# A change to a kernel

A Trainium2 kernel in Tile for eight cores. Each change is traced through the code before it is run; then its result is given, and at the end why.

## The inputs

From the reference program:

~~~python
D_MODEL = 1024
BATCH = 1
SEQ = 1024
DEPTH = 2
HEAD_DIM = 64
GRID_W = 64
NA_HEADS = 4
SW_HEADS = 6
SW_KV_HEADS = 2
AX_HEADS = 6
AX_KV_HEADS = 2
MIX_WIDTH = (NA_HEADS + SW_HEADS + AX_HEADS) * HEAD_DIM
NA_WIN_ROWS = 8
NA_WIN_COLS = 16
SW_RADIUS = 128
BLOCK = 128
T5_BUCKETS = 32
T5_MAX_DIST = 128
ROPE_THETA = 10000.0
FFN_HIDDEN = ((8 * D_MODEL + 3 * 256 - 1) // (3 * 256)) * 256
IN_SPLITS = (NA_HEADS * HEAD_DIM, NA_HEADS * HEAD_DIM, NA_HEADS * HEAD_DIM,
             SW_HEADS * HEAD_DIM, SW_KV_HEADS * HEAD_DIM, SW_KV_HEADS * HEAD_DIM,
             AX_HEADS * HEAD_DIM, AX_KV_HEADS * HEAD_DIM, AX_KV_HEADS * HEAD_DIM)
IN_WIDTH = sum(IN_SPLITS)
GROUP_WIDTHS = (NA_HEADS * HEAD_DIM, SW_HEADS * HEAD_DIM, AX_HEADS * HEAD_DIM)
EPS = 1e-6
NEG_INF = -1e30
kernel_name = "hybrid_parallel_heads_encoder"
_drawn_inputs = setup_float32
def setup_float32(seed: int = 0) -> dict:
    key = jax.random.key(0)
    ks = jax.random.split(key, 18)
    D = D_MODEL
    L = DEPTH
    F = FFN_HIDDEN
    def nrm(k, shape, scale):
        return jax.random.normal(k, shape, jnp.float32) * scale
    return {
        "x": nrm(ks[0], (BATCH, SEQ, D), 1.0),
        "c": nrm(ks[1], (BATCH, D), 1.0),
        "w_mod": nrm(ks[2], (L, D, 6 * D), 0.5 * D ** -0.5),
        "b_mod": nrm(ks[3], (L, 6 * D), 0.01),
        "g_attn": 1.0 + nrm(ks[4], (L, D), 0.01),
        "w_in": nrm(ks[5], (L, D, IN_WIDTH), D ** -0.5),
        "rpb_na": nrm(ks[6], (L, NA_HEADS, 2 * NA_WIN_ROWS - 1, 2 * NA_WIN_COLS - 1), 0.1),
        "sink_sw": nrm(ks[7], (L, SW_HEADS), 0.5),
        "t5_table": nrm(ks[8], (T5_BUCKETS, SW_HEADS), 0.1),
        "gq_ax": 1.0 + nrm(ks[9], (L, HEAD_DIM), 0.01),
        "gk_ax": 1.0 + nrm(ks[10], (L, HEAD_DIM), 0.01),
        "g_group": 1.0 + nrm(ks[11], (L, MIX_WIDTH), 0.01),
        "w_o": nrm(ks[12], (L, MIX_WIDTH, D), MIX_WIDTH ** -0.5),
        "g_ffn": 1.0 + nrm(ks[13], (L, D), 0.01),
        "w_gu": nrm(ks[14], (L, D, 2 * F), D ** -0.5),
        "w_down": nrm(ks[15], (L, F, D), F ** -0.5),
        "g_final": 1.0 + nrm(ks[16], (D,), 0.01),
    }
def setup_float32(seed=0):
    import zlib
    import numpy as np
    out = dict(_drawn_inputs(seed))
    spreads = {}
    factors = {'g_attn': 8.0,
     'rpb_na': 6.647,
     'sink_sw': 8.0,
     't5_table': 7.348,
     'gq_ax': 8.0,
     'gk_ax': 8.0,
     'g_group': 8.0,
     'g_ffn': 8.0,
     'g_final': 5.791}
    for name, (base, spread) in spreads.items():
        noise = np.random.default_rng([zlib.crc32(name.encode()), seed]).standard_normal(out[name].shape)
        drawn = base * np.exp(spread * noise) if base else spread * noise
        out[name] = __import__('jax').numpy.asarray(drawn.astype(out[name].dtype))
    for name, factor in factors.items():
        out[name] = (out[name] * factor).astype(out[name].dtype)
    return out
def setup_inputs():
    return {k: jnp.asarray(v).astype(jnp.bfloat16) for k, v in setup_float32(0).items()}
~~~

## The kernel

This version passes the check below. Parts that the changes do not touch are left out, as marked.

~~~python
import math
import numpy as np
import concourse.bass as bass
from concourse import mybir
from concourse import replica_groups as rg
from concourse.libnrt import PhysicalAddress
from concourse.expressions import smax, smin
F16 = mybir.dt.float16
BF = mybir.dt.bfloat16
F32 = mybir.dt.float32
I32 = mybir.dt.int32
ACT = mybir.ActivationFunctionType
ALU = mybir.AluOpType
AXL = mybir.AxisListType
NEG = -1e30
WINDOW = 1700000
EPS = 1e-6
GROUPS = [list(range(8))]
CORES = ("core_a", "core_b", "hbm")
P = 128
def input_shard_spec():
    return {
        "x": (None, CORES, None),
        "c": (None, CORES),
        "w_mod": (None, CORES, None),
    }
def _t5_onehot():
    rel = np.arange(383, -384, -1)
    n = np.abs(rel)
    nf = np.maximum(n, 8).astype(np.float32)
    large = 8 + (np.log(nf / np.float32(8)) / np.float32(math.log(16.0)) * np.float32(8)).astype(np.int32)
    for edge, val in ((16, 10), (32, 12), (64, 14), (128, 16)):
        large[n == edge] = val
    large = np.minimum(large, 15)
    bucket = (rel > 0) * 16 + np.where(n < 8, n, large)
    oh = np.zeros((33, 768), np.float32)
    for i, r in enumerate(rel):
        oh[bucket[i] if abs(r) <= 128 else 32, i] = 1.0
    return oh
def _na_mask():
    m = np.full((8, P, 10, 64), NEG, np.float32)
    for c in range(8):
        s = min(max(c - 2, 0), 3)
        for q in range(P):
            r, cq = 2 * c + q // 64, q % 64
            rs = min(max(r - 4, 0), 8)
            cs = min(max(cq - 8, 0), 48)
            m[c, q, rs - 2 * s : rs - 2 * s + 8, cs : cs + 16] = 0.0
    return m.reshape(8 * P, 640)
def _rope():
    t = np.arange(1024)
    freqs = (10000.0 ** (-np.arange(0, 32, 2, dtype=np.float32) / 32)).astype(np.float32)
    out = np.zeros((1024, 2, 2, 2, 16), np.float32)
    for a, pos in enumerate((t // 64, t % 64)):
        ang = pos.astype(np.float32)[:, None] * freqs
        out[:, 0, a, 0] = out[:, 0, a, 1] = np.cos(ang)
        out[:, 1, a, 0] = -np.sin(ang)
        out[:, 1, a, 1] = np.sin(ang)
    return out.reshape(1024, 128)
def kernel(tc, ins, outs):
    nc = tc.nc
    import ml_dtypes
    out = outs[0]
    pid = nc.gpsimd.partition_id()
    sel = np.zeros((P, P + 16), np.float32)
    for p in range(P):
        sel[p, p] = 1.0
        sel[p, P + p % 16] = 1.0
    c_id = nc.inline_tensor(sel, name="k_ident")
    c_rope = nc.inline_tensor(_rope(), name="k_rope")
    c_mask = nc.inline_tensor(_na_mask().astype(ml_dtypes.bfloat16), name="k_namask")
    c_oh = nc.inline_tensor(_t5_onehot().astype(ml_dtypes.bfloat16), name="k_t5oh")
    d_sw = nc.dram_tensor("d_sw", [6, 768], BF)
    d_na = nc.dram_tensor("d_na", [8, 1280], BF)
    from contextlib import ExitStack
    with ExitStack() as es:
        cst = es.enter_context(tc.sbuf_pool(name="cst", bufs=1))
        wp = es.enter_context(tc.sbuf_pool(name="wp", bufs=10))
        act = es.enter_context(tc.sbuf_pool(name="act", bufs=1))
        sm = es.enter_context(tc.sbuf_pool(name="sm", bufs=2))
        pp = es.enter_context(tc.sbuf_pool(name="pp", bufs=4))
        pTp = es.enter_context(tc.sbuf_pool(name="pTp", bufs=3))
        s1 = es.enter_context(tc.sbuf_pool(name="s1", bufs=1))
        psS = es.enter_context(tc.psum_pool(name="psS", bufs=2))
        psT = es.enter_context(tc.psum_pool(name="psT", bufs=2))
        psO = es.enter_context(tc.psum_pool(name="psO", bufs=2))
        sync_dep = mybir.DependencyInfo(mybir.DependencyClass.Sync, mybir.DependencyReason.DATA)
        stream = []
        def wdma(out_, in_, after=None):
            n = out_.nbytes()
            if n > 800000:
                h = out_.shape[1] // 2
                wdma(out_[:, 0:h], in_[:, 0:h], after)
                return wdma(out_[:, h:], in_[:, h:], after)
            d = nc.sync.dma_start(out=out_, in_=in_)
            if after is not None:
                tc.add_manual_dep(d.ins, after.ins.name, sync_dep, reason="the send goes first")
            flight = n
            for prev, pn in reversed(stream):
                flight += pn
                if flight > WINDOW:
                    tc.add_manual_dep(d.ins, prev.ins.name, sync_dep, reason="weight window")
# ... lines 103 to 106 left out
        def behind(ins, *prev):
            for p_ in prev:
                tc.add_manual_dep(ins.ins, p_.ins.name, no_sync, reason="issue order")
            return ins
        ccol = cst.tile([P, 1], BF, name="ccol")
        nc.scalar.dma_start(out=ccol[:], in_=ins["c"][:, :].rearrange("o p -> p o"))
        idsel = cst.tile([P, P + 16], F32, name="idsel")
        nc.sync.dma_start(out=idsel[:], in_=c_id[:, :])
        identf = idsel[:, 0:P]
        self_ = idsel[:, P : P + 16]
        warm = cst.tile([P, 512], BF, name="warm")
        nc.vector.memset(warm[:], 0.0)
        def warmup(n, *after, sync=None, tag="S"):
            ps = (psS if tag == "S" else psT).tile([P, 512], F32, name="ps_warm", tag=tag)
            for i in range(n):
                m = nc.tensor.matmul(ps[:], lhsT=warm[:, 0:128], rhs=warm[:], start=True, stop=True)
                behind(m, *after)
                if sync is not None and i == 0:
                    tc.add_manual_dep(m.ins, sync.ins.name, sync_dep, reason="warm up later")
            return m
        wm0 = wp.tile([P, 4096], BF, name="wm0", tag="w")
        wdma(wm0[:, 0:2048], ins["w_mod"][0, :, 0:2048])
        xb = cst.tile([P, 1024], BF, name="xb")
        wdma(xb[:], ins["x"][0, :, :])
        cond = cst.tile([P, 1], F32, name="cond")
        junk0 = cst.tile([P, 1], F32, name="junk0")
        table0 = nc.scalar.activation(junk0[:], warm[:, 0:1], ACT.Silu)
        rows = cst.tile([48, P], BF, name="rows")
        brows = cst.tile([96, P], BF, name="brows")
        row_loads = [nc.scalar.dma_start(out=brows[:], in_=ins["b_mod"][:, :].rearrange("l (k p) -> (l k) p", p=P))]
        for i, nm in enumerate(("g_attn", "g_ffn", "g_group")):
            row_loads.append(
                nc.scalar.dma_start(
                    out=rows[16 * i : 16 * i + 16, :], in_=ins[nm][:, :].rearrange("l (k p) -> (l k) p", p=P)
                )
            )
        behind(row_loads[0], table0)
        silu0 = nc.scalar.activation(cond[:], ccol[:], ACT.Silu)
        cond2 = cst.tile([P, 2], F16, name="cond2")
        nc.vector.tensor_copy(cond2[:, 0:1], cond[:])
        cond_ready = nc.vector.tensor_tensor(cond2[:, 1:2], cond[:], cond2[:, 0:1], op=ALU.subtract)
        setup = wp.tile([P, 4096], BF, name="setup", tag="w")
        oh = setup[0:33, 0:768]
        nc.sync.dma_start(out=oh, in_=c_oh[:, :])
        rp = setup[0:8, 1536:2001]
        nc.sync.dma_start(out=rp, in_=ins["rpb_na"][:, :, :, :].rearrange("l h a c -> (l h) (a c)"))
        rope = cst.tile([P, 2, 64], F32, name="rope")
        nc.gpsimd.dma_start(out=rope[:].rearrange("p a b -> p (a b)"), in_=c_rope[bass.ds(pid * P, P), :])
        gqk = cst.tile([P, 2, 2, 64], BF, name="gqk")
        nc.gpsimd.dma_start(out=gqk[:, 1, :, :], in_=ins["gk_ax"][:, :].partition_broadcast(P))
        t5 = cst.tile([33, 6], BF, name="t5")
        nc.vector.memset(t5[:], NEG)
        behind(nc.scalar.dma_start(out=t5[0:32, :], in_=ins["t5_table"][:, :]), silu0)
        nc.gpsimd.dma_start(out=gqk[:, 0, :, :], in_=ins["gq_ax"][:, :].partition_broadcast(P))
        def load_win(l):
            w = ins["w_in"]
            ch = []
            for spans in (((1152, 1408), (1792, 2048)), ((1408, 1792),), ((256, 768),), ((768, 1152),), ((0, 256),)):
                t = wp.tile([P, 8, sum(b - a for a, b in spans)], BF, name="w_in", tag="w")
                o = 0
                for a, b in spans:
                    wdma(t[:, :, o : o + b - a], w[l, :, a:b].rearrange("(k p) n -> p k n", p=P))
                    o += b - a
                ch.append(t)
            return ch
        def load_wo(l, after):
            ch = []
            for i in range(2):
                t = wp.tile([P, 8, 512], BF, name="w_o", tag="w")
                wdma(t[:], ins["w_o"][l, :, 512 * i : 512 * i + 512].rearrange("(k p) n -> p k n", p=P), after)
                ch.append(t)
            return ch
        def load_gu(l, j):
            t = wp.tile([P, 8, 2, 256], BF, name="w_gu", tag="w")
            for i in range(2):
                wdma(
                    t[:, :, i, :],
                    ins["w_gu"][l, :, 2816 * i + 256 * j : 2816 * i + 256 * j + 256].rearrange("(k p) n -> p k n", p=P),
                )
            return t
        def load_down(l, j):
            n = min(4, 22 - 4 * j)
            t = wp.tile([P, 4, 1024], BF, name="w_dn", tag="w")
            wdma(
                t[:, 0:n, :], ins["w_down"][l, 512 * j : 512 * j + 128 * n, :].rearrange("(k p) n -> p k n", p=P)
            )
            return t
        ident = cst.tile([P, P], F16, name="ident")
        nc.vector.tensor_copy(ident[:], identf)
        identb = cst.tile([P, P], BF, name="identb")
        nc.vector.tensor_copy(identb[:], identf)
        mhalf = cst.tile([P, 8], F32, name="mhalf")
        nc.vector.memset(mhalf[:], -0.5)
        x = act.tile([P, 1024], F32, name="x")
        modcol = cst.tile([P, 96], F32, name="modcol")
        gemvs, evacs, evacs_act = [], [], []
        def gemv(wts, after=None, read_after=()):
            ps = psO.tile([P, 512], F32, name="ps_gemv", tag="O")
            o = 0
            for wt, n in wts:
                for b in range(n):
                    m = nc.tensor.matmul(
                        ps[:, o : o + 2], lhsT=wt[:, 128 * b : 128 * b + 128], rhs=cond2[:], start=True, stop=True
                    )
                    if after is not None and b == 0:
                        behind(m, after)
                    o += 2
            n = o // 2
            part = s1.tile([P, 80], F32, name="part")
            v = ps[:, 0:o].rearrange("p (n two) -> p n two", two=2)
            hi = s1.tile([P, 80], F32, name="part_hi")
            h_ = nc.vector.tensor_copy(hi[:, 0:n], v[:, :, 0])
            if after is not None:
                behind(h_, *(read_after or (evacs[-1],)))
            nc.vector.tensor_tensor(part[:, 0:n], hi[:, 0:n], v[:, :, 1], op=ALU.add)
            return part
        sends, tfs = [], []
        def gather_parts(part, ng):
            send = cst.tile([16, ng, P], F32, name=f"msend{ng}")
            for a in range(0, ng, 4):
                n = min(4, ng - a)
                pt = psT.tile([P, 512], F32, name="ps_tf", tag="T")
# ... lines 229 to 237 left out
            return send, cst.tile([P, ng, P], F32, name=f"mrecv{ng}")
        folds, affs = [], []
        def fold(recv, ng, dst, after=None, summed_after=()):
            ps = psT.tile([P, 512], F32, name="ps_fold", tag="T")
            for g in range(ng):
                folds.append(
                    nc.tensor.matmul(
                        ps[:, 16 * g : 16 * g + 16], lhsT=recv[:, g, :], rhs=self_, start=True, stop=True
                    )
                )
                if after is not None:
                    behind(folds[-1], after)
            end = dst + 16 * ng
            behind(
                nc.vector.tensor_tensor(modcol[:, dst:end], ps[:, 0 : 16 * ng], bcols[:, dst:end], op=ALU.add),
                *summed_after,
            )
        aff = cst.tile([P, 2, 2, 8], F32, name="aff")
        def make_aff(l, f):
            sc = 48 * l + 24 * f + 8
            affs.append(
                nc.vector.scalar_tensor_tensor(
                    out=aff[:, l, f, :],
                    in0=modcol[:, sc : sc + 8],
                    scalar=1.0,
                    in1=gcols[:, 16 * f + 8 * l : 16 * f + 8 * l + 8],
                    op0=ALU.add,
                    op1=ALU.mult,
                )
            )
        warmup(9)
        part = gemv([(wm0, 16)])
        send0, recv0 = gather_parts(part, 1)
        ps = psT.tile([P, 1024], BF, name="ps_t", tag="T")
        tr_a = nc.tensor.transpose(ps[:, 0:48], rows[:], identb[0:48, 0:48])
        gcols = cst.tile([P, 48], F32, name="gcols")
        nc.vector.tensor_copy(gcols[:], ps[:, 0:48])
        ps = psT.tile([P, 1024], BF, name="ps_t", tag="T")
        tr_b = nc.tensor.transpose(ps[:, 0:96], brows[:], identb[0:96, 0:96])
        bcols = cst.tile([P, 96], F32, name="bcols")
        nc.vector.tensor_copy(bcols[:], ps[:, 0:96])
        behind(tr_a, tfs[0])
        behind(tr_b, tfs[0])
        with tc.collective(replica_groups=GROUPS, shared_outs=[recv0[:]], sems=1) as cc:
# ... lines 282 to 284 left out
            cc.wait_inc(cc.sems[0], inc, acquire=[recv0[:]])
        fold(recv0, 1, 0)
        make_aff(0, 0)
        warmup(13, tfs[0], tr_b)
        win0 = load_win(0)
        s_blk = smin(smax(pid - 2, 0), 3)
        w_blk = smin(smax(pid - 1, 0), 5)
        bsw = cst.tile([P, 6, 384], BF, name="bsw")
        mna = cst.tile([P, 640], BF, name="mna")
        bna = cst.tile([64, 2, 4, 704], BF, name="bna")
        def bias_vectors(after):
            swv = setup[0:6, 768:1536]
            for i, n in ((0, 512), (512, 256)):
                ps = psT.tile([P, 512], F32, name="ps_t5", tag="T")
# ... lines 299 to 310 left out
            )
            nc.scalar.dma_start(out=d_na[:, :], in_=rt_)
        def bias_tables(after):
            ld = nc.gpsimd.dma_start(
                out=bsw[:],
                in_=bass.AP(d_sw, 0, [[1, 128], [768, 6], [1, 640]])[
                    :, :, bass.ds((smin(pid, 1) + smax(pid - 6, 0)) * 128, 384)
                ],
            )
            behind(ld, after)
        def na_tables(after):
            ld = nc.gpsimd.dma_start(out=mna[:], in_=c_mask[bass.ds(pid * P, P), :])
            behind(ld, after)
            ld = nc.gpsimd.dma_start(
                out=bna[:].rearrange("p l h k -> p (l h) k"),
                in_=bass.AP(d_na, 1, [[1, 64], [1280, 8], [1, 1216]])[
                    :, :, bass.ds((smin(pid, 2) + smax(pid - 5, 0)) * 128, 704)
                ],
            )
            return behind(ld, after)
        sinkb = cst.tile([P, 2, 6], BF, name="sinkb")
        nsink = cst.tile([P, 2, 6], F32, name="nsink")
        sinkf = cst.tile([P, 2, 6], F32, name="sinkf")
        gfin = cst.tile([P, 1024], BF, name="gfin")
        gfrow = cst.tile([8, P], BF, name="gfrow")
        def sinks(after):
            behind(nc.vector.tensor_scalar(nsink[:], sinkb[:], -1.0, None, op0=ALU.mult), after)
            behind(nc.vector.tensor_copy(sinkf[:], sinkb[:]), after)
        parted = sends[0]
        rt = cst.tile([P, 2, 2, 2, 64], F32, name="rt")
        for i in (1, 0):
            scale = 0.125 if i == 0 else 1.0
            g4 = gqk[:, i, :, :].rearrange("p l (a h c) -> p (l a) h c", a=2, h=2)
            for cs in range(2):
                t4 = rope[:, cs, :].rearrange("p (a h c) -> p a h c", a=2, h=2)
                for l in range(2):
                    o4 = rt[:, l, i, cs, :].rearrange("p (a h c) -> p a h c", a=2, h=2)
                    if cs == 0:
                        behind(
                            nc.vector.scalar_tensor_tensor(
                                out=rt[:, l, i, cs, :], in0=rope[:, cs, :], scalar=scale, in1=gqk[:, i, l, :],
                                op0=ALU.mult, op1=ALU.mult,
                            ),
                            parted,
                        )
                        continue
                    for h in range(2):
                        behind(
                            nc.vector.scalar_tensor_tensor(
# ... lines 360 to 363 left out
                        )
        pows, hts = [], []
        sqh = cst.tile([P, 6, 65], F32, name="sqh")
        nc.vector.memset(sqh[:, :, 64:65], EPS)
        outg = {n: cst.tile([P, n + 1], F32, name=f"outg{n}") for n in (256, 384)}
        for n, o in outg.items():
            nc.vector.memset(o[:, n : n + 1], (EPS * n) ** 0.5)
        def rstd_of(ms, n, tag):
            r = sm.tile([P, 8], F32, name="r" + tag)
            pows.append(nc.gpsimd.tensor_tensor(r[:, 0:n], ms, mhalf[:, 0:n], op=ALU.pow))
            return r
        def row_rstd(src):
            ss = sm.tile([P, 2], F32, name="ssx")
            for i in range(2):
                junk = sm.tile([P, 512], BF, name="junk")
                nc.scalar.activation(junk[:], src[:, 512 * i : 512 * i + 512], ACT.Square, scale=1.0 / 32.0, accum_out=ss[:, i : i + 1])
            t = sm.tile([P, 1], F32, name="sst")
            nc.vector.tensor_scalar(t[:], ss[:, 0:1], ss[:, 1:2], EPS, op0=ALU.add, op1=ALU.add)
            return rstd_of(t[:], 1, "x")
        def modulated(l, f, src):
            r = row_rstd(src)
            hT = s1.tile([P, 8, P], F16, name="hT")
            for i in range(2):
                xr = sm.tile([P, 512], F16, name="xr")
                nc.vector.tensor_scalar(xr[:], src[:, 512 * i : 512 * i + 512], r[:, 0:1], None, op0=ALU.mult)
                pt = psT.tile([P, 4, P], F16, name="ps_h", tag="T")
                for k in range(4):
                    tr(pt[:, k, :], xr[:, 128 * k : 128 * k + 128])
                for k in range(4):
                    a = aff[:, l, f, 4 * i + k : 4 * i + k + 1]
                    b = modcol[:, 48 * l + 24 * f + 4 * i + k : 48 * l + 24 * f + 4 * i + k + 1]
                    if i == 0:
                        nc.scalar.activation(hT[:, 4 * i + k, :], pt[:, k, :], ACT.Identity, bias=b, scale=a)
                    else:
                        hts.append(
                            nc.vector.tensor_scalar(hT[:, 4 * i + k, :], pt[:, k, :], a, b, op0=ALU.mult, op1=ALU.add)
                        )
            return hT
        ORDER = (0, 4, 1, 5, 2, 6, 3, 7)
        def proj(ps, hT, w, after=None):
            for k in ORDER:
                m = nc.tensor.matmul(ps, lhsT=hT[:, k, :], rhs=w[:, k, :], start=(k == 0), stop=(k == 7))
                if after is not None:
                    behind(m, after)
            return m
        def norm_rope(l, i, src, nh, dst, eng=nc.vector, sums_after=(), scale_after=()):
            n = nh * 64
            def heads(t):
                return t.rearrange("p (r g) d -> p r g d", g=2) if len(src.shape) == 4 else t
            nc.scalar.activation(heads(sqh[:, 0:nh, 0:64]), src, ACT.Square, scale=0.125)
            ss = sm.tile([P, 8], F32, name="rss")
# ... lines 415 to 418 left out
            qn = s1.tile([P, 256], F32, name="rqn")
# ... lines 420 to 422 left out
            )
            behind(scaled, *scale_after)
            t1 = s1.tile([P, 256], F32, name="rt1")
            eng.tensor_tensor(
                t1[:, 0:n].rearrange("p (h d) -> p h d", d=64),
                qn[:, 0:n].rearrange("p (h d) -> p h d", d=64),
                rt[:, l, i, 0, :].unsqueeze(1).broadcast_to([P, nh, 64]),
                op=ALU.mult,
            )
            t2 = s1.tile([P, 256], F32, name="rt2")
            t5_ = t2[:, 0:n].rearrange("p (h a s c) -> p h a s c", a=2, s=2, c=16)
            q6 = qn[:, 0:n].rearrange("p (h a s c) -> p h a s c", a=2, s=2, c=16)
            s4 = rt[:, l, i, 1, :].rearrange("p (a s c) -> p a s c", a=2, s=2)
            for s in range(2):
                eng.tensor_tensor(
                    t5_[:, :, :, s, :], q6[:, :, :, 1 - s, :],
                    s4[:, :, s, :].unsqueeze(1).broadcast_to([P, nh, 2, 16]), op=ALU.mult,
                )
            return eng.tensor_tensor(dst, t1[:, 0:n], t2[:, 0:n], op=ALU.add)
        def tr(dst, src):
            return nc.tensor.transpose(dst, src, ident[:])
        gate = cst.tile([P, 4, 1024], F16, name="gate")
        bgate = cst.tile([16, 4, P], BF, name="bgate")
        def second_bias():
            nc.scalar.dma_start(out=gfrow[:], in_=ins["g_final"].rearrange("(j d) -> j d", d=P))
            nc.scalar.dma_start(out=sinkb[:], in_=ins["sink_sw"][:, :].partition_broadcast(P))
            for i in range(4):
                nc.scalar.dma_start(
                    out=bgate[:, i, :],
                    in_=ins["b_mod"][i // 2, 2048 * (1 + i % 2) : 2048 * (2 + i % 2)].rearrange("(j d) -> j d", d=P),
                )
        def second_load(after):
            wma = wp.tile([P, 4096], BF, name="wma", tag="w")
            wdma(wma[:], ins["w_mod"][0, :, 2048:6144])
            return [(wma, 32)]
        def third_load():
            wmb = wp.tile([P, 4096], BF, name="wmb", tag="w")
            wdma(wmb[:], ins["w_mod"][1, :, 0:4096])
            wmc = wp.tile([P, 4096], BF, name="wmc", tag="w")
            wdma(wmc[:, 0:2048], ins["w_mod"][1, :, 4096:6144])
            return [(wmb, 32), (wmc, 16)]
        def exchanged(part, ng):
            msend, mrecv = gather_parts(part, ng)
            with tc.collective(replica_groups=GROUPS, shared_outs=[mrecv[:]], sems=1) as cc:
                inc = cc.remote_dma_broadcast_einops(
                    mrecv[:], msend[:], remote_sem=cc.sems[0], repeat="R j g d -> S (R j) g d"
                )
                cc.wait_inc(cc.sems[0], inc, acquire=[mrecv[:]])
            return mrecv
        def gate_rows(recv, first, i, tag="O"):
            rowsum = cst.tile([16, 2, P], F16, name=f"rowsum{i}")
            ps = (psO if tag == "O" else psT).tile([P, 512], F32, name="ps_rows", tag=tag)
            nc.tensor.matmul(
                ps[0:16, 0:256], lhsT=self_, rhs=recv[:, first : first + 2, :].rearrange("p g d -> p (g d)"),
                start=True, stop=True,
            )
            nc.vector.tensor_tensor(
                rowsum[:].rearrange("p g d -> p (g d)"), ps[0:16, 0:256],
                bgate[:, 2 * i : 2 * i + 2, :].rearrange("p g d -> p (g d)"), op=ALU.add,
            )
            return rowsum
        def spread(dst, rows_, first, idn):
            n = rows_.shape[0]
            for i in range(2):
                pg = psO.tile([P, 512], F32, name="ps_gate", tag="O")
                for j in range(4):
                    r_ = first + 4 * i + j
                    nc.tensor.matmul(
                        pg[:, 128 * j : 128 * j + 128], lhsT=idn[0:n, r_ : r_ + 1].broadcast_to([n, P]),
                        rhs=rows_, start=True, stop=True,
                    )
                nc.scalar.copy(dst[:, 512 * i : 512 * i + 512], pg[:])
        pe_last = []
        def transposed(p, nb, on_act):
            pt = psT.tile([P, 8, P], F16, name="ps_pt", tag="T")
            for b in range(nb):
                last = tr(pt[:, b, :], p[:, 128 * b : 128 * b + 128])
            pe_last.append(last)
            pT = pTp.tile([P, 8, P], F16, name="pT")
            if on_act:
                e = nc.scalar.copy(pT[:, 0:nb, :], pt[:, 0:nb, :])
            else:
                e = nc.vector.tensor_scalar(
                    pT[:, 0:nb, :].bitcast(I32), pt[:, 0:nb, :].bitcast(I32), 0, None, op0=ALU.bitwise_or
                )
                (evacs_act if on_act else evacs).append(e)
            return pT
        yT = act.tile([P, 8, P], F16, name="yT")
        def finish_group(l, O, nh, den, blk0):
            n = nh * 64
            ri = sm.tile([P, 6], F32, name="ri")
            nc.vector.reciprocal(ri[:, 0:nh], den)
            o = outg[n]
            nc.vector.tensor_tensor(
                o[:, 0:n].rearrange("p (h d) -> p h d", d=64),
                O[:, 0:n].rearrange("p (h d) -> p h d", d=64),
                ri[:, 0:nh].unsqueeze(2).broadcast_to([P, nh, 64]),
                op=ALU.mult,
            )
            junk = sm.tile([P, 512], BF, name="junk")
            ss = sm.tile([P, 1], F32, name="ssg")
            nc.scalar.activation(junk[:, 0 : n + 1], o[:], ACT.Square, scale=n**-0.5, accum_out=ss[:])
            r = rstd_of(ss[:], 1, "g")
            y = sm.tile([P, 384], F16, name="yg")
            nc.vector.tensor_scalar(y[:, 0:n], o[:, 0:n], r[:, 0:1], None, op0=ALU.mult)
            return y
        def place_group(l, y, nh, blk0):
            nb = nh // 2
            pt = psT.tile([P, 8, P], F16, name="ps_pt", tag="T")
            for b in range(nb):
                tr(pt[:, b, :], y[:, 128 * b : 128 * b + 128])
            for b in range(nb):
                col = 32 + 8 * l + blk0 + b
                if nh == 6:
                    nc.scalar.mul(yT[:, blk0 + b, :], pt[:, b, :], gcols[:, col : col + 1])
                else:
                    nc.vector.tensor_scalar(
                        yT[:, blk0 + b, :], pt[:, b, :], gcols[:, col : col + 1], None, op0=ALU.mult
                    )
        def residual(ps, g, scale, src):
            tmp = s1.tile([P, 1024], F32, name="tmp", tag="tmp")
            for i in range(2):
                sl = slice(512 * i, 512 * i + 512)
                first = nc.vector.scalar_tensor_tensor(
                    out=tmp[:, sl], in0=ps[i][:], scalar=scale, in1=g[:, sl], op0=ALU.mult, op1=ALU.mult
                )
                if i == 1:
                    behind(first, done)
                done = nc.vector.tensor_tensor(x[:, sl], src[:, sl], tmp[:, sl], op=ALU.add)
            return done
        for l in range(2):
            win = win0 if l == 0 else load_win(1)
            hT = modulated(l, 0, xb if l == 0 else x)
            kv1 = s1.tile([P, 256], F16, name="kv1")
            kv2 = s1.tile([P, 768], F16, name="kv2")
            kt = s1.tile([P, 512], F16, name="kt")
            pA = psS.tile([P, 512], F32, name="ps_s", tag="S")
# ... lines 560 to 562 left out
            pt = psT.tile([P, 8, P], F16, name="ps_pt", tag="T")
            tr(pt[:, 0, :], kt[:, 0:128])
            nc.vector.tensor_copy(kv1[:, 0:128], pt[:, 0, :])
            every = act.tile([P, 8192], F16, name="every", tag="every")
            eax = every[:, 0:2048].rearrange("p (r f) -> p r f", r=8)
            eot = every[:, 2048:8192].rearrange("p (r f) -> p r f", r=8)
            with tc.collective(replica_groups=GROUPS, shared_outs=[every[:]], sems=2) as cc:
                incs = [cc.remote_dma_broadcast_einops(eax, kv1[:], remote_sem=cc.sems[0], repeat="R p f -> S p R f")]
                q = s1.tile([P, 1024], F16, name="q")
                pQ = psO.tile([P, 384], F32, name="ps_o", tag="O")
# ... lines 573 to 577 left out
                pB = psS.tile([P, 512], F32, name="ps_s", tag="S")
# ... lines 579 to 581 left out
                qT0 = s1.tile([P, 1, P], F16, name="qT0")
                pt = psT.tile([P, 8, P], F16, name="ps_pt", tag="T")
# ... lines 584 to 588 left out
                pt = psT.tile([P, 8, P], F16, name="ps_pt", tag="T")
# ... lines 590 to 599 left out
                pD = psO.tile([P, 384], F32, name="ps_o", tag="O")
                proj(pD[:], hT, win[3], last_b)
                pE = psT.tile([P, 256], F32, name="ps_e", tag="T")
# ... lines 603 to 605 left out
                for e_, sem, inc in zip((eax, eot), cc.sems, incs):
                    behind(cc.wait_inc(sem, inc, acquire=[e_]), pows[-1])
            qT1 = s1.tile([P, 2, P], F16, name="qT1")
            qT2 = s1.tile([P, 5, P], F16, name="qT2")
            def rest_of_q(kept):
                rest = norm_rope(
                    l, 0, qax[:, 1:3], 4, q[:, 128:384], nc.gpsimd, sums_after=(roped_q,), scale_after=(qT0_ready,)
                )
                pt = psT.tile([P, 8, P], F16, name="ps_pt", tag="T")
# ... lines 615 to 618 left out
                nc.scalar.mul(qsw, pD[:].rearrange("p (g r d) -> p g r d", g=2, r=3), 0.125)
                nc.scalar.mul(q[:, 768:1024], pE[:], 0.125)
                pt = psT.tile([P, 8, P], F16, name="ps_pt", tag="T")
                for r in range(5):
                    behind(tr(pt[:, r, :], q[:, 384 + 128 * r : 512 + 128 * r]), kept)
                nc.vector.tensor_copy(qT2[:], pt[:, 0:5, :])
                return rest
            def words(dst, src):
                return nc.gpsimd.tensor_copy(dst.bitcast(I32), src.bitcast(I32))
            def windows(after):
                ksw = s1.tile([P, 3, P], F16, name="ksw")
                first = words(ksw[:], eot[:, bass.ds(w_blk, 3), 0:128])
                behind(first, after)
                vsw = s1.tile([P, 3, P], F16, name="vsw")
                words(vsw[:], eot[:, bass.ds(w_blk, 3), 384:512])
                kna = s1.tile([P, 2, 5, P], F16, name="kna")
                for j in range(2):
                    words(
                        kna[:, j, :, :], eot[:, bass.ds(s_blk, 5), 128 + 128 * j : 256 + 128 * j]
                    )
                vna = s1.tile([P, 5, 256], F16, name="vna")
                last = words(vna[:], eot[:, bass.ds(s_blk, 5), 512:768])
                return ksw, vsw, kna, vna, last
            class G:
                pass
            def group(kind, nh, blk0):
                g_ = G()
                g_.kind, g_.nh, g_.blk0 = kind, nh, blk0
                g_.den = sm.tile([P, 6], F32, name="den" + kind)
                g_.nm = sm.tile([P, 6], F32, name="nm" + kind)
                g_.O = None
                return g_
            gax, gsw, gna = group("a", 6, 5), group("s", 6, 2), group("n", 4, 0)
            items = [(gax, 3 * g + r, r, g) for r in range(3) for g in range(2)]
            items += [(gsw, 3 * g + r, r, g) for r in range(3) for g in range(2)]
            items += [(gna, 2 * j + g, j, g) for j in range(2) for g in range(2)]
            def front(it):
                G_, h, r, g = it
                rows_ = slice(64 * g, 64 * g + 64)
                p = pp.tile([P, 1024], F16, name="p")
                nmh, rs = G_.nm[:, h : h + 1], G_.den[:, h : h + 1]
                if G_.kind == "a":
                    S = psS.tile([P, 1024], F32, name="ps_s", tag="S")
                    for i in range(2):
                        m = nc.tensor.matmul(
                            S[:, 512 * i : 512 * i + 512], lhsT=(qT0[rows_, 0, :] if r == 0 else qT1[rows_, r - 1, :]),
                            rhs=eax[rows_, 4 * i : 4 * i + 4, 0:128], start=True, stop=True,
                        )
                    qk.append(m)
# ... lines 668 to 670 left out
                sb = sm.tile([P, 640], F32, name="sb")
                if G_.kind == "s":
                    S = psS.tile([P, 512], F32, name="ps_s", tag="S")
                    n, bias_, lim = 384, bsw[:, h, ::-1], nsink[:, l, h : h + 1]
                    nc.tensor.matmul(S[:, 0:384], lhsT=qT2[rows_, r, :], rhs=ksw[rows_, :, :], start=True, stop=True)
                else:
                    S = psS.tile([P, 1024], F32, name="ps_s", tag="S")
                    n, bias_, lim = 640, mna[:], 3e38
                    for a, b in ((0, 4), (4, 5)):
                        for i in range(2):
                            nc.tensor.matmul(
                                S[64 * i : 64 * i + 64, 128 * a : 128 * b], lhsT=identb[0:64, 0:64],
                                rhs=bna[:, l, h, 64 * i + 640 - 128 * b : 64 * i + 640 - 128 * a][:, ::-1],
                                start=True, stop=False,
# ... lines 685 to 692 left out
            def middle(it, p, on_act):
                return transposed(p, {"a": 8, "s": 3, "n": 5}[it[0].kind], on_act)
            def back(it, pT):
                G_, h, r, g = it
                if G_.O is None:
                    G_.O = psO.tile([P, 512], F32, name="ps_o", tag="O")
                nb = {"a": 8, "s": 3, "n": 5}[G_.kind]
                for b in range(nb):
                    v = {
                        "a": lambda: eax[:, b, 128 + 64 * g : 192 + 64 * g],
                        "s": lambda: vsw[:, b, 64 * g : 64 * g + 64],
                        "n": lambda: vna[:, b, 64 * h : 64 * h + 64],
                    }[G_.kind]()
                    nc.tensor.matmul(
                        G_.O[:, 64 * h : 64 * h + 64], lhsT=pT[:, b, :], rhs=v, start=(b == 0), stop=(b == nb - 1)
                    )
            def finish(G_):
                if G_.kind == "s":
                    es_ = sm.tile([P, 6], F32, name="es")
                    nc.vector.tensor_tensor(es_[:], G_.nm[:], sinkf[:, l, :], op=ALU.add)
                    nc.scalar.activation(es_[:], es_[:], ACT.Exp)
                    nc.vector.tensor_tensor(G_.den[:], G_.den[:], es_[:], op=ALU.add)
                G_.y = finish_group(l, G_.O, G_.nh, G_.den[:, 0 : G_.nh], G_.blk0)
            exps, trs, todo, qk = {}, {}, {}, []
            for n_ in range(len(items) + 3):
                if n_ < len(items):
                    exps[n_] = front(items[n_])
                if n_ == 1:
                    kept = warmup(8, qk[-1], tag="T")
                    rest = rest_of_q(kept)
                    if l == 0:
                        bias_tables(rest)
                        rest = na_tables(rest)
                        wo = load_wo(0, rest)
                        mod_w1 = third_load()
                    ksw, vsw, kna, vna, win_copied = windows(rest)
                if n_ >= 3:
                    G_ = items[n_ - 3][0]
                    back(items[n_ - 3], trs.pop(n_ - 3))
                    if n_ - 2 == len(items) or items[n_ - 2][0] is not G_:
                        finish(G_)
                        todo[n_ + 3] = G_
                if 2 <= n_ < len(items) + 2:
                    it = items[n_ - 2]
                    trs[n_ - 2] = middle(it, exps.pop(n_ - 2), n_ in (3, 5, 9, 11, 13, 15, 17))
                if n_ in todo:
                    G_ = todo.pop(n_)
                    place_group(l, G_.y, G_.nh, G_.blk0)
                if n_ >= 3:
                    G_ = items[n_ - 3][0]
                    for _ in range(4):
                        nc.tensor.matmul(G_.O[:, 384:512], lhsT=warm[:, 0:128], rhs=warm[:, 0:128], start=True, stop=True)
                if l == 0 and n_ == 5:
                    sinks(evacs[-1])
                if l == 0 and n_ == 5:
                    mrecv = exchanged(gemv(mod_w, pe_last[-1]), 2)
                if l == 0 and n_ == 13:
                    rowsum0 = gate_rows(mrecv, 0, 0)
                    spread(gate[:, 0, :], rowsum0[:, 0, :], 0, ident)
            for G_ in todo.values():
                place_group(l, G_.y, G_.nh, G_.blk0)
            po = [psO.tile([P, 512], F32, name="ps_o", tag="O") for _ in range(2)]
            order = [(k, i) for k in (5, 6, 7, 2, 3, 4) for i in range(2)] + [(k, i) for i in range(2) for k in (0, 1)]
            for k, i in order:
                m = nc.tensor.matmul(
                    po[i][:], lhsT=yT[:, k, :], rhs=wo[i][:, k, :], start=(k == 5), stop=(k == 1),
                )
            warmup(5 if l == 0 else 17, m)
            added = residual(po, gate[:, 2 * l, :], 1.0, xb if l == 0 else x)
            if l == 0:
                fold(mrecv, 2, 16, m, (added,))
                make_aff(0, 1)
                part1 = gemv(mod_w1, folds[-1], (affs[-1],))
                warmup(7, folds[-1])
            hT = modulated(l, 1, x)
            if l == 1:
                full = act.tile([P, 8, 1024], BF, name="full", tag="every")
                behind(nc.gpsimd.memset(full[:, 1:8].bitcast(I32), 0), pows[-1])
            hhT = act.tile([P, 22, P], F16, name="hhT")
            for j in range(11):
                w = load_gu(l, j)
                ps = psS.tile([P, 512], F32, name="ps_s", tag="S")
                for k in ORDER:
                    nc.tensor.matmul(
                        ps[:], lhsT=hT[:, k, :], rhs=w[:, k, :, :].rearrange("p a n -> p (a n)"),
                        start=(k == 0), stop=(k == 7),
                    )
                sg = sm.tile([P, 256], F32, name="sg")
                nc.scalar.activation(sg[:], ps[:, 0:256], ACT.Silu)
                hh = sm.tile([P, 256], F16, name="hh")
                nc.vector.scalar_tensor_tensor(
                    out=hh[:], in0=sg[:], scalar=1.0 / 16.0, in1=ps[:, 256:512], op0=ALU.mult, op1=ALU.mult
                )
                pt = psT.tile([P, 8, P], F16, name="ps_pt", tag="T")
                for b in range(2):
                    tr(pt[:, b, :], hh[:, 128 * b : 128 * b + 128])
                nc.vector.tensor_copy(hhT[:, 2 * j : 2 * j + 2, :], pt[:, 0:2, :])
                if l == 0 and j == 1:
                    mrecv1 = exchanged(part1, 3)
                if l == 0 and j == 7:
                    fold(mrecv1, 3, 48)
                    make_aff(1, 0)
                    make_aff(1, 1)
                    rowsum1 = gate_rows(mrecv1, 1, 1, "T")
                    spread(gate[:, 2, :], rowsum1[:, 0, :], 0, ident)
                if l == 0 and j == 9:
                    spread(gate[:, 3, :], rowsum1[:, 1, :], 8, ident)
                if l == 0 and j == 3:
                    spread(gate[:, 1, :], rowsum0[:, 1, :], 8, ident)
                if l == 0 and j == 5:
                    spread(gfin, gfrow[:], 0, identb)
            pd = [psO.tile([P, 512], F32, name="ps_o", tag="O") for _ in range(2)]
            dn, prev = [], None
            for j in range(6):
                w = load_down(l, j)
                dn.append(w)
            order = [(f, i) for f in range(18) for i in range(2)] + [(f, i) for i in range(2) for f in range(18, 22)]
            for f, i in order:
                m = nc.tensor.matmul(
                    pd[i][:], lhsT=hhT[:, f, :], rhs=dn[f // 4][:, f % 4, 512 * i : 512 * i + 512],
                    start=(f == 0), stop=(f == 21),
                )
                if prev is not None:
                    behind(m, prev)
                prev = m if f >= 17 else None
            if l == 0:
                warmup(17, m)
            residual(pd, gate[:, 2 * l + 1, :], 16.0, x)
        r = row_rstd(x)
        yo = s1.tile([P, 1024], BF, name="yo", tag="tmp")
        halves = (slice(0, 512), slice(512, 1024))
        for h in halves:
            nc.vector.scalar_tensor_tensor(
                out=yo[:, h], in0=x[:, h], scalar=r[:, 0:1], in1=gfin[:, h], op0=ALU.mult, op1=ALU.mult
            )
        rows_out = out[0, :, :].rearrange("(r p) f -> p r f", r=8)
        with tc.collective(replica_groups=GROUPS, shared_outs=[full[:]], sems=2) as cc:
            for arm in tc.SwitchCoreId([mybir.EngineType.Pool], n=128):
                rank = arm.logical % 8
                phys = [rg.logical_to_physical_core_id(arm.logical - rank + r, arm.node_id_4) for r in range(8)]
                masks = [rg.get_dma_mask_from_physical(phys[r], phys[0]) for r in range(1, 8)]
                if rank == 0:
                    cc.wait_entry_barrier(synchronizes=[full[:]])
                    for h, sem in zip(halves, cc.sems):
                        cc.wait_inc(sem, sum(bin(m).count("1") for m in masks), acquire=[full[:, 1:8, h]])
                    continue
                dst = PhysicalAddress.from_phys(phys[0])
                for h, sem in zip(halves, cc.sems):
                    cc.remote_dma(
                        full[:, rank, h], yo[:, h], remote_sem=sem, pid=dst.pnc, routing_id=dst.rid,
                        dma_engine_mask=masks[rank - 1],
                    )
# ... lines 845 to 848 left out
~~~

## The check

Each version is built for the chip and then run in the instruction-level simulator with its race detector on. The run must end, and the outputs must be finite and agree with the reference within bounds. A version can fail by a data race, a semaphore race, a deadlock, NaN or inf, wrong values, a read of memory that it has not written, or a refusal by the build. The simulator fills memory that was never written with NaN and refuses most reads of bytes that still belong to an earlier tile. Tile gives a tile its slot at its first write; tiles of one tag take their slots in the order in which the code first writes them, while other ready work may be reordered; a deadlock over slots is found when the kernel is built. The race detector takes semaphore waits and drains, with what follows from them, as order. Queue order serves between TensorE's matmuls and transposes, except in the row-tile case below; on another engine it does not order a compute instruction's write after an earlier compute instruction's read, whatever the distance. It also counts as data races, when nothing orders them, two engines on one PSUM bank and 32-partition quadrant, reads included; two matmuls from different row tiles of one tiling mode into one bank and quadrant; and two Pool instructions in which different Q7 cores both read or both write the same 16 partitions, the cores being counted from each operand's start partition. A wait on an engine's compute instruction covers its earlier compute instructions. Most reads of SBUF or PSUM bytes last written under another tensor's name are refused, padding included.

## Change 1, to the kernel above

~~~diff
--- before.py
+++ after.py
@@ -71,6 +71,7 @@
     c_mask = nc.inline_tensor(_na_mask().astype(ml_dtypes.bfloat16), name="k_namask")
     c_oh = nc.inline_tensor(_t5_onehot().astype(ml_dtypes.bfloat16), name="k_t5oh")
     d_sw = nc.dram_tensor("d_sw", [6, 768], BF)
+    d_gate = nc.dram_tensor("d_gate", [4, 1024], F16)
     d_na = nc.dram_tensor("d_na", [8, 1280], BF)
     from contextlib import ExitStack
     with ExitStack() as es:
@@ -332,7 +333,6 @@
         nsink = cst.tile([P, 2, 6], F32, name="nsink")
         sinkf = cst.tile([P, 2, 6], F32, name="sinkf")
         gfin = cst.tile([P, 1024], BF, name="gfin")
-        gfrow = cst.tile([8, P], BF, name="gfrow")
         def sinks(after):
             behind(nc.vector.tensor_scalar(nsink[:], sinkb[:], -1.0, None, op0=ALU.mult), after)
             behind(nc.vector.tensor_copy(sinkf[:], sinkb[:]), after)
@@ -444,7 +444,6 @@
         gate = cst.tile([P, 4, 1024], F16, name="gate")
         bgate = cst.tile([16, 4, P], BF, name="bgate")
         def second_bias():
-            nc.scalar.dma_start(out=gfrow[:], in_=ins["g_final"].rearrange("(j d) -> j d", d=P))
             nc.scalar.dma_start(out=sinkb[:], in_=ins["sink_sw"][:, :].partition_broadcast(P))
             for i in range(4):
                 nc.scalar.dma_start(
@@ -492,6 +491,21 @@
                         rhs=rows_, start=True, stop=True,
                     )
                 nc.scalar.copy(dst[:, 512 * i : 512 * i + 512], pg[:])
+        def gate_write(rowsum, i, f):
+            r_ = slice(8 * f, 8 * f + 8)
+            return nc.gpsimd.dma_start(out=d_gate[2 * i + f, :].rearrange("(j d) -> j d", d=P), in_=rowsum[r_, f, :])
+        def gate_load(a, b):
+            return nc.gpsimd.dma_start(
+                out=gate[:, a:b, :], in_=bass.AP(d_gate, 1024 * a, [[0, P], [1024, b - a], [1, 1024]])
+            )
+        def late_loads(after):
+            behind(gate_load(2, 4), after)
+            behind(
+                nc.gpsimd.dma_start(
+                    out=gfin[:], in_=ins["g_final"].rearrange("(o d) -> o d", o=1).partition_broadcast(P)
+                ),
+                after,
+            )
         pe_last = []
         def transposed(p, nb, on_act):
             pt = psT.tile([P, 8, P], F16, name="ps_pt", tag="T")
@@ -640,7 +654,7 @@
                 last = words(vna[:], eot[:, bass.ds(s_blk, 5), 512:768])
                 return ksw, vsw, kna, vna, last
             class G:
-                pass
+                behind(gate_load(1, 2), pows[-1])
             def group(kind, nh, blk0):
                 g_ = G()
                 g_.kind, g_.nh, g_.blk0 = kind, nh, blk0
@@ -726,6 +740,8 @@
                         wo = load_wo(0, rest)
                         mod_w1 = third_load()
                     ksw, vsw, kna, vna, win_copied = windows(rest)
+                    if l == 1:
+                        late_loads(win_copied)
                 if n_ >= 3:
                     G_ = items[n_ - 3][0]
                     back(items[n_ - 3], trs.pop(n_ - 3))
@@ -738,7 +754,7 @@
                 if n_ in todo:
                     G_ = todo.pop(n_)
                     place_group(l, G_.y, G_.nh, G_.blk0)
-                if n_ >= 3:
+                if n_ >= 3 and n_ - 2 < len(items) and items[n_ - 2][0] is items[n_ - 3][0]:
                     G_ = items[n_ - 3][0]
                     for _ in range(4):
                         nc.tensor.matmul(G_.O[:, 384:512], lhsT=warm[:, 0:128], rhs=warm[:, 0:128], start=True, stop=True)
@@ -749,6 +765,7 @@
                 if l == 0 and n_ == 13:
                     rowsum0 = gate_rows(mrecv, 0, 0)
                     spread(gate[:, 0, :], rowsum0[:, 0, :], 0, ident)
+                    gate_write(rowsum0, 0, 1)
             for G_ in todo.values():
                 place_group(l, G_.y, G_.nh, G_.blk0)
             po = [psO.tile([P, 512], F32, name="ps_o", tag="O") for _ in range(2)]
@@ -789,18 +806,6 @@
                 nc.vector.tensor_copy(hhT[:, 2 * j : 2 * j + 2, :], pt[:, 0:2, :])
                 if l == 0 and j == 1:
                     mrecv1 = exchanged(part1, 3)
-                if l == 0 and j == 7:
-                    fold(mrecv1, 3, 48)
-                    make_aff(1, 0)
-                    make_aff(1, 1)
-                    rowsum1 = gate_rows(mrecv1, 1, 1, "T")
-                    spread(gate[:, 2, :], rowsum1[:, 0, :], 0, ident)
-                if l == 0 and j == 9:
-                    spread(gate[:, 3, :], rowsum1[:, 1, :], 8, ident)
-                if l == 0 and j == 3:
-                    spread(gate[:, 1, :], rowsum0[:, 1, :], 8, ident)
-                if l == 0 and j == 5:
-                    spread(gfin, gfrow[:], 0, identb)
             pd = [psO.tile([P, 512], F32, name="ps_o", tag="O") for _ in range(2)]
             dn, prev = [], None
             for j in range(6):
@@ -816,8 +821,16 @@
                     behind(m, prev)
                 prev = m if f >= 17 else None
             if l == 0:
-                warmup(17, m)
-            residual(pd, gate[:, 2 * l + 1, :], 16.0, x)
+                warmup(8, m)
+            added = residual(pd, gate[:, 2 * l + 1, :], 16.0, x)
+            if l == 0:
+                fold(mrecv1, 3, 48, m, (added,))
+                make_aff(1, 0)
+                make_aff(1, 1)
+                rowsum1 = gate_rows(mrecv1, 1, 1)
+                warmup(6, folds[-1])
+                gate_write(rowsum1, 1, 0)
+                gate_write(rowsum1, 1, 1)
         r = row_rstd(x)
         yo = s1.tile([P, 1024], BF, name="yo", tag="tmp")
         halves = (slice(0, 512), slice(512, 1024))
~~~

### Trace

1. The diff in order.
 - `d_gate` is a new DRAM tensor [4, 1024] F16.
 - `gfrow` and its load go.
 - `gate_write` stores eight rowsum partitions into one `d_gate` row. `gate_load(a, b)` reads rows a..b-1 into `gate[:, a:b, :]` on all 128 partitions. `late_loads` loads rows 2 and 3, and `gfin`.
 - The body of `class G` becomes `behind(gate_load(1, 2), pows[-1])`.
 - For l == 1, `late_loads(win_copied)` runs at `n_ == 1`.
 - The four dummy matmuls into `G_.O[:, 384:512]` are skipped on a group's last item.
 - `gate_write(rowsum0, 0, 1)` is added at l == 0, `n_ == 13`.
 - The j == 3, 5, 7, 9 blocks leave the FFN loop. They held the spreads of gate 1, 2 and 3 and of gfin, the fold at 48, `make_aff(1, *)` and `rowsum1`.
 - After layer 0's down projection come `warmup(8, m)`, the residual, the fold at 48, two `make_aff`, `gate_rows` (now tag O), `warmup(6, ...)` and two `gate_write`.

2. Shapes of the new DMAs. `gate_write(rowsum0, 0, 1)` has r_ = 8:16 and source `rowsum0[8:16, 1, :]`, which is [8, 128]. Its destination is `d_gate[1, :]` seen as [8, 128]. The removed `spread(gate[:, 1, :], rowsum0[:, 1, :], 8, ident)` selected the same partitions, 8 to 15. For rowsum1, f = 0 gives row 2 from partitions 0:8, and f = 1 gives row 3 from 8:16. These match the removed spreads with first = 0 and first = 8. The dtype of `rowsum`, `d_gate` and `gate` is F16 throughout, so nothing is cast between them. The load pattern `[[0, P], [1024, b - a], [1, 1024]]` repeats only its source, and the Trainium skill's DMA page permits a source that repeats. For a = 1, b = 2 it covers elements 1024 to 2047 of 4096, within bounds.

3. Are the operands legal for Pool's queue? `rowsum` is in SBUF, `d_gate` in DRAM and `gate` in SBUF. No PSUM operand appears, so these moves are legal.

4. When does the class body run? A Python class body executes as the class statement is reached, not when `G()` is called. The statement stands in `for l in range(2)`, before `gax, gsw, gna = group(...)`, and no `if` guards it. It therefore emits one load at l = 0 and another at l = 1. The names `behind`, `gate_load` and `pows` belong to the enclosing function, so they resolve. `pows` is already indexed as `pows[-1]` in the collective above, so it is not empty.

5. Who writes `d_gate` row 1 before the l = 0 load? The only writer of row 1 is `gate_write(rowsum0, 0, 1)`, under `if l == 0 and n_ == 13`. That sits in the item loop, after the class statement. `rowsum0` itself comes from `mrecv`, whose exchange is written at `n_ == 5`. Rows 2 and 3 are written later still, after the down projection. `d_gate` has no input data and no initial store. In program order the first access to row 1 is therefore a read.

6. Could scheduling place that read after the write? Dependencies come from access history in program order. The load comes first, so the later write waits on it, as a write after a read, and not the reverse. `pows[-1]` at the class statement is an earlier power instruction and orders nothing against `gate_write`. Nothing makes the l = 0 load wait for row 1 to be filled.

7. Is what it loads consumed? With l = 0 the second residual is `residual(pd, gate[:, 2 * l + 1, :], 16.0, x)`, so it reads `gate[:, 1, :]`. The old writer, the spread at j == 3, is gone. The second `gate_load(1, 2)` is at l = 1, after this residual in program order, and so waits for its read. Layer 0 thus multiplies `ps * 16` by the contents of never-written DRAM, which the simulator fills with NaN. `tmp` becomes NaN, then `x` in all 1024 columns. `row_rstd`, layer 1 and `yo` inherit it. This holds on every schedule and every core.

8. The l = 1 rows. `gate_load(2, 4)` follows the two `gate_write` calls at the end of layer 0, so both rows are written by then. Gate 2 is read after l = 1's output projection, and gate 3 after its down projection. `gfin` is loaded in l = 1 and read after the loop. These loads have writers before them in program order; the row 1 load alone does not.

9. PSUM slots after the move. psS takes 2 × [P, 1024] F32, which is four banks; psT and psO take two each, eight in all. `gate_rows(mrecv1, 1, 1)` needs a psO slot after both `pd` tiles. The residual reads `pd` and waits for neither `rowsum1` nor the fold, so a slot comes free and no cycle forms. `fold(mrecv1, 3, 48, m, (added,))` takes psT and its add follows `added`, already issued. Layer 1's first `modulated` reads `aff` from `make_aff(1, 0)`, written before it.

10. Skipped dummies. At n_ = 8 the finished item is 5 and `items[6]` is gsw, so the condition is false and gax gets none. At n_ = 3 both items are gax and four run. At the last trip, n_ = 18, `n_ - 2` is 16, equal to `len(items)`, so short circuit avoids `items[16]`. Fewer writes reach `G_.O`, and columns 384 to 511 have no reader in the printed lines.

11. Weighing. One fault stands: the class body's layer 0 load of `d_gate` row 1 precedes its sole write, and layer 0's residual uses the result. It is certain. The first event is a read of unwritten DRAM. By the stated behaviour such bytes are supplied as NaN rather than refused, so the expected symptom is NaN at that load or in the residual. A report naming the unwritten read itself is the nearest alternative.

Verdict before the run: it produces NaN or inf (chance of passing: 3 in 100).

### Result

The version produced NaN or inf.

~~~text
concourse.bass_interp.WorkerFailure: Worker process crashed during simulation: 1 (exit code 1), 2 (exit code 1), 3 (exit code 1), 4 (exit code 1), 5 (exit code 1), 6 (exit code 1), 7 (exit code 1), 8 (exit code 1)
Worker 1 raised bass_rust.NonfiniteError: d_gate has 131072 nan elements, 100%
(The other workers' errors are in this exception's `raised`, and on stderr.)
~~~

## Trying a fix

Step 5 found it. `d_gate has 131072 nan elements, 100%` is the read made by `gate_load(1, 2)` in the body of `class G`: 128 copies of the 1024 elements of row 1. A load placed after `gate_write(rowsum0, 0, 1)` and before layer 0's second residual is needed.

~~~diff
--- before.py
+++ after.py
@@ -655,5 +655,5 @@
                 return ksw, vsw, kna, vna, last
             class G:
-                behind(gate_load(1, 2), pows[-1])
+                pass
             def group(kind, nh, blk0):
                 g_ = G()
@@ -783,4 +783,6 @@
                 warmup(7, folds[-1])
             hT = modulated(l, 1, x)
+            if l == 0:
+                behind(gate_load(1, 2), pows[-1])
             if l == 1:
                 full = act.tile([P, 8, 1024], BF, name="full", tag="every")
~~~

The row 1 load now follows its write at `n_ == 13` and precedes its reader, so the tracked access to `d_gate` makes it wait for data. Rows 2 and 3 keep their order. No tile, slot or PSUM access is added, and one load replaces two. The remaining risk is a fault hidden by the early stop, in the moved fold at 48, the last-item dummies or `late_loads`; none is visible in the printed lines. Chance of passing: 88 in 100.

The patched version passed the check.

The run confirms that the row 1 load was the fault and that the moved load passes; the patched version was not run on a chip. The patch cures the fault, since layer 0's second residual now reads the stored gate. It gives up no part of the change. Directly after `gate_write(rowsum0, 0, 1)` is another place for the load; that placement was not run. The run tested both hunks together.

## Why change 1 failed

The deciding rule comes from the code's program order, with the check's NaN fill: a dependency is taken from the accesses already emitted, so a read emitted before its buffer's only write never waits for it. Before the change, `spread(gate[:, 1, :], rowsum0[:, 1, :], 8, ident)` at j == 3 took the row from SBUF after `rowsum0` was written. On a chip the harm is real too: layer 0's `residual(pd, gate[:, 2 * l + 1, :], 16.0, x)` would multiply by whatever that DRAM held before this run's gate was written (not run).

The trace in hindsight. Steps 4 to 6 decided it, and they hold. The result settles step 11's doubt about where the NaN shows: the message names `d_gate` itself, so the run stopped at the load, and step 7's spread through `tmp` and `x` was not reached. The row 2 and 3 loads of step 8, the bank count of step 9 and the skipped dummies of step 10 are unchanged in the patched version, which passes with them. No second fault showed. Step 8's sentence that these loads have writers before them holds for rows 2 and 3 of `d_gate` only: the `gfin` load reads the input `g_final`, which needs no writer. Step 10's absence of a reader for columns 384 to 511 rests on printed lines only, since parts of the kernel are left out; `finish_group` is printed whole and reads `O[:, 0:n]` with `n` at most 384.

To carry over. When a change passes data through a new DRAM tensor that starts without contents, find the first read of each row in emission order, counting class bodies as code run where they stand, and check that a write of that row is emitted earlier.
